# A change to a kernel

A Trainium2 kernel in raw Bass for eight cores. Each change is traced through the code before it is run; then its result is given, and at the end why.

## The inputs

From the reference program:

~~~python
D_MODEL = 1024
BATCH = 8
SEQ = 2048
DEPTH = 1
DEC_BATCH = 128
DEC_SEQ = 8
PAST_LEN = 16384
PAGE_SIZE = 128
MIX_DIM = D_MODEL
CONV_DIM = MIX_DIM // 2
CONV_HEADS = 8
CONV_W = 3
POOL_DIM = MIX_DIM - CONV_DIM
POOL_WINDOWS = (2, 4, 8, 16)
POOL_GROUPS = len(POOL_WINDOWS)
POOL_GDIM = POOL_DIM // POOL_GROUPS
POOL_HIST = max(POOL_WINDOWS) - 1
IN_DIM = 3 * CONV_DIM + POOL_DIM
D_FF = 2816
EPS = 1e-6
kernel_name = "hybrid_conv_pool_macaron_decode_step"
def setup_inputs(seed: int = 0) -> dict:
    key = jax.random.key(seed)
    ks = jax.random.split(key, 24)
    f = jnp.float32
    nrm = lambda k, shape, s: jax.random.normal(k, shape, f) * s
    return {
        "x_prompt": nrm(ks[0], (BATCH, SEQ, D_MODEL), 1.0),
        "x_sample": nrm(ks[1], (DEC_BATCH, DEC_SEQ, D_MODEL), 1.0),
        "state_conv": nrm(ks[2], (DEC_BATCH, CONV_W - 1, CONV_DIM), 0.5),
        "state_pool": nrm(ks[3], (DEC_BATCH, POOL_HIST, POOL_DIM), 1.0),
        "norm_ffn1": 1.0 + nrm(ks[4], (D_MODEL,), 0.05),
        "ffn1_gate": nrm(ks[5], (D_MODEL, D_FF), D_MODEL ** -0.5),
        "ffn1_up": nrm(ks[6], (D_MODEL, D_FF), D_MODEL ** -0.5),
        "ffn1_down": nrm(ks[7], (D_FF, D_MODEL), D_FF ** -0.5),
        "norm_mix": 1.0 + nrm(ks[8], (D_MODEL,), 0.05),
        "w_in": nrm(ks[9], (D_MODEL, IN_DIM), D_MODEL ** -0.5),
        "conv_w": nrm(ks[10], (CONV_W, CONV_DIM), CONV_W ** -0.5),
        "pool_w": nrm(ks[11], (POOL_GROUPS, POOL_GDIM, POOL_GDIM), POOL_GDIM ** -0.5),
        "pool_scale": 1.0 + nrm(ks[12], (POOL_DIM,), 0.05),
        "w_out": nrm(ks[13], (MIX_DIM, D_MODEL), MIX_DIM ** -0.5),
        "norm_ffn2": 1.0 + nrm(ks[14], (D_MODEL,), 0.05),
        "ffn2_gate": nrm(ks[15], (D_MODEL, D_FF), D_MODEL ** -0.5),
        "ffn2_up": nrm(ks[16], (D_MODEL, D_FF), D_MODEL ** -0.5),
        "ffn2_down": nrm(ks[17], (D_FF, D_MODEL), D_FF ** -0.5),
        "norm_final": 1.0 + nrm(ks[18], (D_MODEL,), 0.05),
    }
~~~

## The kernel

This version passes the check below. Parts that the changes do not touch are left out, as marked.

~~~python
import numpy as np
from collections import namedtuple
from contextlib import ExitStack
import concourse.bass as bass
import concourse.mybir as mybir
from concourse.bass_utils import run_bass_kernel_spmd
F32 = mybir.dt.float32
BF16 = mybir.dt.bfloat16
ALU = mybir.AluOpType
AF = mybir.ActivationFunctionType
NCORES = 8
D = 1024
DFF = 2816
KC = 8
TP = 2048
TS = 128
NTOK = TP + TS
NT = 17
SSEQ = 16
ST = 8
CONVD = 512
POOLD = 512
EPS = 1e-6
WINDOWS = (2, 4, 8, 16)
NPAIR = 11
STANDARD = frozenset((0, 11, 22, 33, 43))
BLOCKS = [[0], [1, 2], [3, 4], [5, 6], [7, 8], [9, 10]]
NHP = 2
MIX_ORDER = [0, 1, 2, 3, 4, 5, 6, 8, 7]
GU = namedtuple("GU", "n P jj tok0 N")
PR = namedtuple("PR", "n P mat m")
VV = namedtuple("VV", "P mat")
VC = namedtuple("VC", "P mat x")
MU = namedtuple("MU", "P x")
WC = namedtuple("WC", "P mat k")
TC = namedtuple("TC", "h k")
SG = namedtuple("SG", "n P")
DN = namedtuple("DN", "m blk tt dh")
DL = namedtuple("DL", "m blk i c0 N")
SQ = namedtuple("SQ", "n tt")
HP = namedtuple("HP", "n tt gi")
TR = namedtuple("TR", "n tt p")
FN = namedtuple("FN", "n tt")
FS = namedtuple("FS", "n tt")
WARM = namedtuple("WARM", "k")
PM = namedtuple("PM", "n g pr")
CV = namedtuple("CV", "n g i")
CA = namedtuple("CA", "n g i")
TB = namedtuple("TB", "n g i")
HL = namedtuple("HL", "n g i")
PX = namedtuple("PX", "n g pr")
HI = namedtuple("HI", "n g gi")
MP = namedtuple("MP", "n g pr")
CB = namedtuple("CB", "n g i")
PW = namedtuple("PW", "n g pr")
DT = namedtuple("DT", "n g gi")
WO = namedtuple("WO", "n g ti dh")
LW = namedtuple("LW", "P pch")
LM = namedtuple("LM", "what")
LD = namedtuple("LD", "what")
GB = namedtuple("GB", "k i")
def mix_tiles(g):
    return [16] if g == 8 else [2 * g, 2 * g + 1]
def spread(core, fill, lo, hi):
    out = []
    done = 0
    for i, c in enumerate(core):
        out.append(c)
        want = 0 if i < lo else len(fill) if i >= hi - 1 else (i - lo + 1) * len(fill) // (hi - lo)
        while done < want:
            out.append(fill[done])
            done += 1
    return out + fill[done:]
def pass_tiles(h):
    return list(range(8)) if h % 2 == 0 else list(range(8, 17))
class Plan:
    def __init__(self):
# ... lines 78 to 80 left out
        self.tr = 0
        self.mul_of = {}
        self.mul_at = {}
        self.prod_of = {}
# ... lines 85 to 90 left out
        self.pw_of = {}
        self.tail = []
        self.pending = []
        self.start()
        for h in (0, 1):
            self.half(h)
        self.n_prod1 = self.count.get(PR, 0)
        self.last_down(1)
        self.add((LD, "zero"))
        self.mixer()
        for h in (2, 3):
            self.half(h)
    def num(self, kind):
        self.count[kind] = self.count.get(kind, 0) + 1
        return self.count[kind] - 1
    def add(self, *us):
        for u in us:
            self.put(u)
    def put(self, u):
        kind = u[0]
        if kind in (VV, VC, MU, WC, TC, WARM, LW, LM, LD, GB):
            self.units.append(kind(*u[1:]))
            return
        if kind is PR:
            P, mat, m = u[1:]
            if m == 3:
                self.seq_of[P, mat] = len(self.seq_of)
            self.units.append(PR(self.num(PR), P, mat, m))
            self.prod_of[P, mat, m] = self.count[PR]
        elif kind is GU:
            self.units.append(GU(self.num(GU), *u[1:]))
            self.mul_of[u[1]] = self.count[GU]
            for tt in range(u[3] // 128, (u[3] + u[4]) // 128):
                self.mul_at[u[1], tt] = self.count[GU]
        elif kind is SG:
            self.sg_of[u[1]] = self.num(SG)
            self.units.append(SG(self.sg_of[u[1]], u[1]))
        elif kind in (DN, DL):
            self.units.append(kind(self.num(DN), *u[1:]))
            for P in u[1]:
                self.down_of[P] = self.count[DN]
        elif kind in (SQ, FS):
            self.norm_of[u[1]] = self.num(SQ)
            self.units.append(kind(self.norm_of[u[1]], u[1]))
        elif kind in (HP, FN):
# ... lines 136 to 143 left out
    def start(self):
        def gu(q, jj):
            return (GU, 0, jj, 256 * q, 256)
        def norm(tt):
            return (SQ, tt), (HP, tt, 0)
        self.add((GB, 0, 0), (WARM, 8), *norm(0), *norm(1))
        self.add((TR, 0, True), (TR, 1, True), (WARM, 2), *norm(2))
        self.add(gu(0, 0), (SQ, 3), (HP, 3, 0), (TR, 2, True))
        self.add(gu(0, 1), (TR, 3, True), *norm(4), (LW, 1, "g"))
        self.add(gu(1, 0), *norm(5), (TR, 4, True), (LW, 1, "u"))
        self.add(gu(1, 1), (TR, 5, True), *norm(6), (LW, 0, "d"))
        self.add(gu(2, 0), (TR, 6, True), *norm(7))
        self.add(gu(2, 1), (TR, 7, True), (LW, 2, "g"))
        self.add(gu(3, 0), gu(3, 1))
    def downs(self, h, pairs):
        blk = tuple(11 * h + p for p in pairs)
        return [(DN, blk, tt, dh) for tt in pass_tiles(h) for dh in range(2)]
    def strassen(self, P):
        core = [(PR, P, 0, 3), (PR, P, 0, 4), *self.tail, (PR, P, 0, 1), (PR, P, 0, 5), (VV, P, 0), (PR, P, 0, 2),
                (PR, P, 1, 3), (PR, P, 1, 4), (PR, P, 0, 6), (PR, P, 0, 7), (VC, P, 0, 22), (VC, P, 0, 11),
                (PR, P, 1, 1), (PR, P, 1, 5), (VV, P, 1), (MU, P, 12), (PR, P, 1, 2), (MU, P, 21)]
        self.tail = [(PR, P, 1, 6), (PR, P, 1, 7), (VC, P, 1, 22), (VC, P, 1, 11)]
        return core
    def standard(self, P, tok):
        core = [(GU, P, jj, tok + 512 * k, 512) for k in range(2) for jj in range(2)]
        core[1:1] = self.tail
        self.tail = []
        return core
    def half(self, h):
        B = NPAIR * h
        tok = 128 * pass_tiles(h)[0]
        h_strassen = any(B + q not in STANDARD for q in range(NPAIR))
        for p in range(NPAIR):
            P = B + p
            if P in STANDARD:
                core = self.standard(P, tok) if P else []
            else:
                core = self.strassen(P)
            if h % 2:
                core.append((SG, P))
            downs = self.pending
            if p % 2:
                n = len(downs) // 2 if p == 1 else len(downs) * 5 // 8
                downs, self.pending = downs[:n], downs[n:]
            else:
                self.pending = []
            if P == 43:
                self.finish(downs + core)
                return
            if p == 0:
                n = len([u for u in core if u[0] is not SG])
                core = spread(core[:n], downs[:11], n - 4, n) + core[n:] + downs[11:]
            elif p > 1 and p % 2 == 0:
                if P in STANDARD:
                    core = downs + core
                else:
                    core = spread(core, downs, 0, core.index((PR, P, 1, 5)))
            else:
                lo = core.index((PR, P, 1, 3)) if p > 1 and P not in STANDARD else 0
                core = spread(core, downs, lo, len(core) - 1)
            sums = []
            if p == 0 and h_strassen:
                i = max([k for k, u in enumerate(core) if u[0] is GU] + [-1]) + 1
                j = max(i - 4, 0)
                core[j:i] = [(TC, h, k) for k in range(3)] + core[j:i] + [(TC, h, k) for k in range(3, 5 + h % 2)]
            if p < 10 and (P + 1 not in STANDARD or (P + 1) % NPAIR and h_strassen):
                sums += [(WC, P + 1, mat, k) for k in ((5, 2) if P + 1 in STANDARD else (5, 2, 1, 7, 6))
                         for mat in range(2)]
            if p == 0:
                core = spread(core, sums, len(core) // 2, len(core) + 1)
            else:
                core = spread(core, sums, 4, len(core) - 2)
            core = spread(core, self.steps(h, p), 4, len(core) - 4)
            if P + 2 <= 43 and P not in (20, 21):
                late = [(LW, P + 2, "g"), (LW, P + 2, "u")]
                if P == 0:
                    late = [late[1], (LW, 1, "d"), (LW, 2, "d")]
                if P in STANDARD:
                    core += late
                else:
                    core.insert(next(k for k, u in enumerate(core) if u[:4] == (PR, P, 0, 5)), late[0])
                    core.insert(next(k for k, u in enumerate(core) if u[:4] == (PR, P, 1, 1)) + 1, late[1])
            if P == 20:
                core.append((LM, "early"))
            elif P == 21:
                i = 2 if P in STANDARD else next(k for k, u in enumerate(core) if u[:4] == (PR, P, 0, 5))
                core[i:i] = [(LM, "i0"), (LM, "i1")]
                core += self.tail
                self.tail = []
                core += [(LM, "i3p")]
            self.add(*core)
            blk = [b for b in BLOCKS if b[-1] == p]
            if blk:
                self.pending = self.downs(h, blk[0]) + [(LW, B + q + 3, "d") for q in blk[0]
                                                        if B + q + 3 <= 43 and B + q + 3 not in (22, 23, 24)]
    def steps(self, h, p):
        out = []
        if h == 0 and 1 <= p <= 9:
            out = [(SQ, p + 7), (HP, p + 7, 0), (TR, p + 7, False)]
        elif h == 1 and 1 <= p <= 8:
            out = [(SQ, p - 1), (HP, p - 1, 1), (TR, p - 1, False)]
            if p == 1:
                out = [(GB, 1, 1), (LD, "gbc2")] + out
        elif h == 2 and p == 0:
            out = [(SQ, 15), (HP, 14, 0), (TR, 14, False), (HP, 15, 0), (TR, 15, False)]
        elif h == 3 and 1 <= p <= 8:
            out = [(FS, p - 1), (FN, p - 1)]
            if p == 1:
                out = [(GB, 3, 1)] + out
        return out
    def finish(self, core):
        gu = [u for u in core if u[0] is GU]
        i = core.index(gu[2])
        rest = [u for u in core[i:] if u[0] is GU]
        sg = [u for u in core if u[0] is SG]
        self.add(*core[:i], *sg)
        downs = [u for u in self.downs(3, BLOCKS[-1])]
        first = downs[0:8]
        self.add(rest[0], *first[0:4], rest[1])
        order = first[4:] + downs[8:16]
        later = []
        k = 0
        for tt in (8, 9):
            later += [(k + 1, (FS, tt)), (k + 3, (FN, tt))]
            k += 1
        for j, u in enumerate(order):
            self.add(u)
            if u[3] == 1:
# ... lines 272 to 275 left out
        for w in later:
            self.add(w[1])
        for i, (c0, n) in enumerate(((0, 512), (512, 256), (768, 256))):
            self.add((DL, downs[0][1], i, c0, n))
    def last_down(self, h):
        core = self.pending
        self.pending = []
        self.add(*core)
    def conv(self, g, i):
        self.cv_of[g, i] = self.count.get(CV, 0)
        self.add((CV, g, i))
    def behind(self, g, i, *kinds):
        for kind in kinds:
            self.units.append(kind(self.cv_of[g, i], g, i))
    def halo(self, g, i):
        if g != 8:
            self.units.append(HL(4 * g + i, g, i))
    def pool_in(self, g, pr):
        self.pw_of[g, pr] = self.count.get(PW, 0)
        self.add((PW, g, pr))
    def pool_copy(self, g, pr):
        self.units.append(PX(self.pw_of[g, pr], g, pr))
    def mean(self, g, gi):
        n = self.num(DT)
        self.units.extend([DT(n, g, gi), HI(n, g, gi)])
    def maps(self, g):
        n = self.count.get(PM, 0)
        self.add((PM, g, 0), (PM, g, 1))
        self.units.extend([MP(n, g, 0), MP(n + 1, g, 1)])
        self.pm_of[g] = n + 2
    def out(self, g, ti, dh):
        self.add((WO, g, ti, dh))
        self.wo_of[g] = self.count[WO]
    def mixer(self):
        for k, g in enumerate(MIX_ORDER):
            before = MIX_ORDER[k - 1] if k else None
            tiles = mix_tiles(before) if k else []
            late = [8 + 3 * k + j for j in range(3)] if k < 3 else []
            final = k == len(MIX_ORDER) - 1
            if k == 0:
                self.halo(g, 0)
# ... lines 317 to 321 left out
            if k == 0:
                self.add((LM, "o"), (LD, "mixer_in"))
            if k and not final:
                self.pool_in(g, 0)
            self.behind(g, 0, CA, TB)
            if late:
                self.add((SQ, late[0]))
            if k and not final:
                self.pool_copy(g, 0)
            self.halo(g, 1)
            self.behind(g, 0, CB)
            if k and not final:
                self.pool_in(g, 1)
            self.conv(g, 1)
            if k:
                self.mean(g, 0)
            self.behind(g, 1, CA, TB)
            if late:
                self.add((HP, late[0], 1), (TR, late[0], False), (SQ, late[1]))
            if k:
                self.pool_copy(g, 1)
# ... lines 343 to 345 left out
            if k:
# ... lines 347 to 352 left out
                self.mean(g, 3)
            if len(tiles) > 1:
                self.out(before, 1, 0)
            if len(tiles) > 1:
                self.out(before, 1, 1)
            if late:
                self.add((HP, late[1], 1), (TR, late[1], False), (SQ, late[2]))
            self.conv(g, 2)
            if k == 0:
                self.pool_in(g, 0), self.pool_in(g, 1)
            if len(tiles) > 1:
                self.add((SQ, tiles[1]))
            self.behind(g, 2, CA, TB)
            if late:
                self.add((HP, late[2], 1), (TR, late[2], False))
            if k:
                self.add((HP, tiles[0], 0), (TR, tiles[0], False))
# ... lines 370 to 376 left out
            self.behind(g, 3, CA, TB)
            if len(tiles) > 1:
                self.add((HP, tiles[1], 0), (TR, tiles[1], False))
            self.behind(g, 3, CB)
            self.maps(g)
            if not final and MIX_ORDER[k + 1] != 8:
                self.halo(MIX_ORDER[k + 1], 0)
            if g == 8:
# ... lines 385 to 393 left out
def build_nc():
    nc = bass.Bass("TRN2", target_bir_lowering=False)
    def din(name, shape):
        return nc.dram_tensor(name, list(shape), F32, kind="ExternalInput").ap()
    def dout(name, shape):
        return nc.dram_tensor(name, list(shape), F32, kind="ExternalOutput").ap()
# ... lines 400 to 423 left out
    xres = nc.alloc_sbuf_tensor("xres", [128, NT, D], F32)
    hT = nc.alloc_sbuf_tensor("hT", [128, KC, NTOK], BF16)
    W = nc.alloc_sbuf_tensor("wts", [128, 24 * 1024], BF16)
    TX = nc.alloc_sbuf_tensor("tx", [128, 3072], F32)
    TXS = nc.alloc_sbuf_tensor("txs", [128, 512], F32)
    AT = nc.alloc_sbuf_tensor("at", [128, 3072], F32)
    aTs = nc.alloc_sbuf_tensor("ats", [128, 3, 2, 128], BF16)
    SCR = nc.alloc_sbuf_tensor("scr", [128, 4096], F32)
    hp = nc.alloc_sbuf_tensor("hp", [128, NHP, D], BF16)
    junk = nc.alloc_sbuf_tensor("junk", [128, D], BF16)
    gbc = nc.alloc_sbuf_tensor("gbc", [128, 2, D], F32)
    stt = nc.alloc_sbuf_tensor("stt", [128, 32], F32)
    nhalf = nc.alloc_sbuf_tensor("nhalf", [128, 1], F32)
    deps = nc.alloc_sbuf_tensor("deps_t", [128, 1], F32)
    cw = nc.alloc_sbuf_tensor("cw", [128, 16], F32)
    rc = nc.alloc_sbuf_tensor("rc", [128, 16], F32)
# ... lines 440 to 443 left out
    def sbuf(k):
        return SCR[:, 512 * k:512 * k + 512]
    def scratch(P, mat):
        k = 2 * (plan.seq_of[P, 0] // 2 % 2) if mat == 0 else 6
        return sbuf(k), sbuf(k + 1)
# ... lines 449 to 465 left out
    ps = [nc.alloc_psum_tensor("ps%d" % b, [128, 512], F32) for b in range(8)]
    plan = Plan()
    units = plan.units
    ffn_w = ((ffn1_gate, ffn1_up, ffn1_down), (ffn2_gate, ffn2_up, ffn2_down))
    CELL = {("p", i): 10 + i for i in range(4)}
    CELL.update({("o", i): 16 + i for i in range(8)})
    for i, cells in enumerate(((0, 1, 2), (3, 4, 5), (6, 14, 15), (7, 8, 9))):
        CELL.update(zip((("B", i), ("C", i), ("u", i)), cells))
    def cell(nm, i):
        return W[:, CELL[nm, i] * 1024:(CELL[nm, i] + 1) * 1024]
    def slot_no(P, mat):
        return (2 * P + mat) % 5 if P < 22 else (2 * (P - 23) + mat) % 5
    def w_base(P, mat):
        return (10 + 2 * mat) * 1024 if P == 22 else 3584 * slot_no(P, mat)
    def raw(P, mat):
        return W[:, w_base(P, mat):w_base(P, mat) + 2048].rearrange("p (j k f) -> p j k f", j=2, k=8)
    def blkw(P, mat, k):
        return W[:, w_base(P, mat) + 512 * k:w_base(P, mat) + 512 * (k + 1)]
    def wd(P):
        return W[:, 18432 + 2048 * (P % 3):18432 + 2048 * (P % 3 + 1)].rearrange("p (j d) -> p j d", j=2)
    W_OF = {1: 4, 2: 5, 3: 0, 4: 3, 5: 6, 6: 2, 7: 1}
    W_SUM = {1: (0, 3, ALU.add, 4), 2: (2, 3, ALU.add, 5), 5: (0, 1, ALU.add, 6), 6: (0, 2, ALU.subtract, 2),
             7: (3, 1, ALU.subtract, 1)}
    W_ORDER = (5, 2, 1, 7, 6)
    def tok_blk(h, k, half):
        t0 = 128 * pass_tiles(h)[0] + 512 * half
        return hT[:, 4 * k:4 * k + 4, t0:t0 + 512]
    def rhs_of(h, m):
        if m in (1, 6, 7):
            return tx[:, (1, 6, 7).index(m), :, :]
        return {2: tok_blk(h, 0, 0), 3: tok_blk(h, 0, 1), 4: tok_blk(h, 1, 0), 5: tok_blk(h, 1, 1)}[m]
    def stat(n, j):
        return stt[:, (n % 4) * 4 + j:(n % 4) * 4 + j + 1]
    def geom(g):
        if g == 8:
            return True, TP, TS, SSEQ, ST, 15
        return False, g * 256, 256, 1, 256, 16
    def v3(ap, s):
        return ap.rearrange("p (s t) -> p s t", s=s)
    def psh(h):
        return ps[h][:, 0:256]
    def p_ext(g, gi):
        if g == 8:
            return pexts[:, gi, :].rearrange("p (s e) -> p s e", s=SSEQ)
        return pext[:, gi, :].rearrange("p (s e) -> p s e", s=1)
    def v_ext(g, n, i):
        if g == 8:
            return vexts[:, i, :].rearrange("p (s e) -> p s e", s=SSEQ)
        return vext[:, n % 2, :].rearrange("p (s e) -> p s e", s=1)
    PB = (4, 7)
# ... lines 516 to 522 left out
    LASTMIX = plan.count[CV]
# ... lines 524 to 532 left out
    TC_NO = {}
    for u in units:
        if type(u) is TC:
            TC_NO[u.h, u.k] = len(TC_NO) + 1
    WC_NO = {}
    for u in units:
# ... lines 539 to 541 left out
    for u in units:
        if type(u) in (DN, WO, DL):
            res_no[u] = len(res_no) + 1
    res_at = {}
    done_of = {}
    for u in units:
        if type(u) in (DN, WO):
            tt = u.tt if type(u) is DN else mix_tiles(u.g)[u.ti]
            done_of[tt] = res_no[u]
        elif type(u) in (SQ, FS):
# ... lines 552 to 554 left out
    for u in units:
        if type(u) in (DN, WO, DL):
# ... lines 557 to 559 left out
            seen_bank[bk] = res_no[u]
    mixbase = {g: k for k, g in enumerate(MIX_ORDER)}
    with ExitStack() as es:
        def sem(name):
            return es.enter_context(nc.semaphore(name))
        s_id, s_gate, s_up, s_down, s_tr = sem("s_id"), sem("s_gate"), sem("s_up"), sem("s_down"), sem("s_tr")
        s_prod, s_sample = sem("s_prod"), sem("s_sample")
        s_cub, s_pin, s_map, s_out = sem("s_cub"), sem("s_pin"), sem("s_map"), sem("s_out")
        a_silu, a_sq, a_tr = sem("a_silu"), sem("a_sq"), sem("a_tr")
        a_copy, a_s12, a_s11, a_sam = sem("a_copy"), sem("a_s12"), sem("a_s11"), sem("a_sam")
        a_c, a_b, a_tb, a_halo, a_keep = sem("a_c"), sem("a_b"), sem("a_tb"), sem("a_halo"), sem("a_keep")
        a_pext, a_hist, a_map, a_last = sem("a_pext"), sem("a_hist"), sem("a_map"), sem("a_last")
        v_init, v_mul, v_res, v_norm, v_tr = sem("v_init"), sem("v_mul"), sem("v_res"), sem("v_norm"), sem("v_tr")
        v_v, v_c, v_mp, v_mc, v_sam = sem("v_v"), sem("v_c"), sem("v_mp"), sem("v_mc"), sem("v_sam")
        v_tc, v_wc = sem("v_tc"), sem("v_wc")
        v_cu, v_conv, v_mix, v_mean, v_gbc, v_last = (sem("v_cu"), sem("v_conv"), sem("v_mix"), sem("v_mean"),
                                                      sem("v_gbc"), sem("v_last"))
# ... lines 577 to 595 left out
        for u in units:
            if type(u) is LW:
                mat = "gud".index(u.pch)
                key = ("d", u.P % 3) if mat == 2 else slot_no(u.P, mat)
                if u.P == 22 and mat < 2:
# ... lines 601 to 616 left out
        def hp_slot(n):
            return hp[:, hp_no[n] % NHP, :]
        def wait_hp_free(e, n):
            k = hp_no[n] - NHP
            if k >= 0 and order_hp[k] in tr_unit:
                o = order_hp[k]
                if tr_unit[o].p is None:
                    e.wait_ge(q_tr[tr_wait[o][0]], tr_wait[o][1])
                else:
                    e.wait_ge(s_tr, tr_unit[o].p + 1)
        def wait_hT(e, n):
            if tr_unit[n].p is None:
                e.wait_ge(q_tr[tr_wait[n][0]], tr_wait[n][1])
            elif tr_unit[n].p % 2 == 0:
                e.wait_ge(a_tr, tr_unit[n].p // 2 + 1)
            else:
                e.wait_ge(v_tr, tr_unit[n].p // 2 + 1)
        def wait_used(e, P, mat):
            if mat == 2:
                e.wait_ge(s_down, plan.down_of[P])
            elif P in STANDARD:
                e.wait_ge((s_gate, s_up)[mat], plan.mul_of[P])
            else:
                e.wait_ge(s_prod, products[P, mat, 7])
            if mat < 2 and P in plan.sg_of:
                e.wait_ge(s_sample, plan.sg_of[P] + 1)
        def wait_raw(e, P, mat):
            if P == 0 and mat < 2:
                e.wait_ge(q_piece["gu"[mat], 0], 16)
                e.wait_ge(q_piece["gu"[mat], 1], 16)
            elif P == 22 and mat < 2:
                e.wait_ge(q_p22[mat], 16)
            elif mat == 2:
                e.wait_ge(q_wd[P % 3], 16 * loads_of[P, 2])
            else:
                e.wait_ge(q_ring[slot_no(P, mat)], 16 * loads_of[P, mat])
        @block.sync
        def _(e):
            def load_x(tt):
                e.dma_start(out=xres[:, tt, :], in_=xp[tt * 128:(tt + 1) * 128, :] if tt < 16 else xs[:, :]).then_inc(
                    q_x[tt], 16)
            def load_gbc(k, i, g_ap):
                e.dma_start(out=gbc[:, i, :], in_=g_ap.partition_broadcast(128)).then_inc(q_gbc[k], 16)
# ... lines 660 to 672 left out
            for u in units:
# ... lines 674 to 677 left out
                elif type(u) is LD and u.what == "gbc2":
                    e.wait_ge(v_norm, max(hp_no[k] for k in norm1_no.values()) + 1)
                    load_gbc(2, 0, norm_ffn2)
                elif type(u) is LD and u.what == "gbc3":
                    e.wait_ge(v_norm, max(hp_no[k] for k in normm_no.values()) + 1)
                    load_gbc(3, 1, norm_final)
                elif type(u) is LD and u.what == "mixer_in":
# ... lines 685 to 707 left out
        def _(e):
            def load(src, dst, done):
                e.dma_start(out=dst, in_=src.rearrange("j p f -> p j f")).then_inc(done, 16)
            def cells(c0, n):
                return W[:, c0 * 1024:(c0 + n) * 1024].rearrange("p (j f) -> p j f", j=n)
            def piece(pch, j):
                mat = "gu".index(pch)
                load(ffn_w[0][mat][j:j + 1], W[:, w_base(0, mat) + 1024 * j:w_base(0, mat) + 1024 * (j + 1)].rearrange(
                    "p (j f) -> p j f", j=1), q_piece[pch, j])
            def pair_load(P, mat):
                p = P % NPAIR
                src = ffn_w[P // 22][mat][2 * p:2 * p + 2]
                if mat == 2:
                    load(src, wd(P), q_wd[P % 3])
                else:
                    load(src, W[:, w_base(P, mat):w_base(P, mat) + 2048].rearrange("p (j f) -> p j f", j=2),
                         q_p22[mat] if P == 22 else q_ring[slot_no(P, mat)])
            def root(n):
                e.wait_ge(a_sq, n + 1)
                e.tensor_tensor(out=stat(n, 1), in0=stat(n, 0), in1=deps[:, :], op=ALU.add).then_inc(p_add, 1)
                e.wait_ge(p_add, n + 1)
                e.tensor_tensor(out=stat(n, 2), in0=stat(n, 1), in1=nhalf[:, :], op=ALU.pow).then_inc(p_root, 1)
# ... lines 730 to 746 left out
            for u in units:
                if type(u) in (SQ, FS) and u.n > 3:
                    root(u.n)
                elif type(u) is LW:
                    mat = "gud".index(u.pch)
                    if mat == 2 and u.P in (22, 23, 24):
                        e.wait_ge(s_out, plan.count[WO])
                    elif u.P == 23:
                        e.wait_ge(s_cub, 3 * LASTMIX)
                    elif u.P == 24:
                        e.wait_ge(s_gate, plan.mul_of[22])
                        e.wait_ge(s_up, plan.mul_of[22])
                    elif before_in[u.P, mat] is not None:
                        if u.P == 25 and mat == 0:
                            e.wait_ge(s_out, plan.count[WO])
# ... lines 762 to 774 left out
                    wait_used(e, 21, 0)
                    wait_used(e, 21, 1)
                    load(w_in[3:12:4], cells(7, 3), q_mix[3])
                    load(w_in[12:16], cells(10, 4), q_mixp)
                elif type(u) is LM and u.what == "o":
                    e.wait_ge(s_down, DN1)
                    e.wait_ge(v_sam, SG1)
                    load(w_out[0:8], cells(16, 8), q_mixo)
                elif type(u) is LM and u.what == "first2":
                    e.wait_ge(s_pin, plan.count[PW])
                    pair_load(22, 0)
                    pair_load(22, 1)
                elif type(u) is LD and u.what == "mixer_in":
                    e.wait_ge(s_down, DN1)
                    e.dma_start(out=poolw[:, :, :], in_=pool_w.rearrange("p (g d) -> p g d", g=4)).then_inc(q_pool, 16)
                elif type(u) is PR and u.m == 4:
                    q = plan.seq_of[u.P, u.mat]
                    s3, s4 = scratch(u.P, u.mat)
                    e.wait_ge(a_copy, 2 * q + 2)
                    e.tensor_tensor(out=s3, in0=s3, in1=s4, op=ALU.add).then_inc(p_w, 1)
                elif type(u) is WC and u.mat == 0:
                    a, b, op, o = W_SUM[u.k]
                    wait_raw(e, u.P, 0)
                    if u.k in (6, 7):
                        e.wait_ge(p_wc, WC_NO[u.P, 0, 2 if u.k == 6 else 5])
                    e.tensor_tensor(out=blkw(u.P, 0, o), in0=blkw(u.P, 0, a), in1=blkw(u.P, 0, b),
                                    op=op).then_inc(p_wc, 1)
                elif type(u) is PW:
                    sample, tok0, N, S, T, H = geom(u.g)
                    L = H + T
                    for gi in (2 * u.pr, 2 * u.pr + 1):
                        w = WINDOWS[gi]
                        cur = p_ext(u.g, gi)
                        bufs = [v3(Sa[:, 0:S * L], S), v3(Sb[:, 0:S * L], S)]
                        fin = v3(wsum[:, gi, 0:N], S)
                        e.wait_ge(a_pext, 4 * mixbase[u.g] + gi + 1)
                        if sums:
                            e.wait_ge(p_sum, sums)
                        lo, sh, k = 0, 1, 0
                        while 2 * sh < w:
                            e.tensor_tensor(out=bufs[k % 2][:, :, lo + sh:L], in0=cur[:, :, lo + sh:L],
                                            in1=cur[:, :, lo:L - sh], op=ALU.add).then_inc(p_sum, 1)
                            sums += 1
                            e.wait_ge(p_sum, sums)
                            cur = bufs[k % 2]
                            lo, sh, k = lo + sh, 2 * sh, k + 1
                        if mixbase[u.g]:
                            e.wait_ge(v_mean, dt_no[MIX_ORDER[mixbase[u.g] - 1], gi] + 1)
                        e.tensor_tensor(out=fin, in0=cur[:, :, H:L], in1=cur[:, :, H - sh:L - sh],
                                        op=ALU.add).then_inc(p_sum, 1)
                        sums += 1
            for i in range(3):
                e.wait_ge(a_last, i + 1)
                e.tensor_tensor(out=stt[:, 19 + i:20 + i], in0=stt[:, 16 + i:17 + i],
                                in1=deps[:, :] if i == 0 else stt[:, 18 + i:19 + i], op=ALU.add).then_inc(p_last, 1)
                e.wait_ge(p_last, i + 1)
            e.tensor_tensor(out=stt[:, 22:23], in0=stt[:, 21:22], in1=nhalf[:, :], op=ALU.pow).then_inc(p_last, 1)
        sum_of = {}
        k = 0
        for u in units:
            if type(u) is PW:
                for gi in (2 * u.pr, 2 * u.pr + 1):
                    k += gi + 1
                    sum_of[u.g, gi] = k
        @block.scalar
        def _(e):
            e.wait_ge(p_init, 1)
            e.activation(out=stt[:, 31:32], in_=nhalf[:, :], func=AF.Silu)
            strassen_before = 0
            standard_before = 0
            for u in units:
                if type(u) in (SQ, FS):
                    if u.n < NT:
                        e.wait_ge(q_x[u.tt], 16)
                    else:
                        e.wait_ge(v_res, res_at[u.n])
# ... lines 851 to 854 left out
                    e.activation(out=junk[:, :], in_=xres[:, u.tt, :], func=AF.Square,
                                 accum_out=stat(u.n, 0)).then_inc(a_sq, 1)
                elif type(u) is TR and u.p is not None and u.p % 2 == 0:
                    e.wait_ge(s_tr, u.p + 1)
                    e.activation(out=hT[:, :, u.tt * 128:(u.tt + 1) * 128],
                                 in_=ps[tr_bank[0]][:, :].bitcast(BF16).rearrange("p (a b) -> p a b", a=KC),
                                 func=AF.Copy).then_inc(a_tr, 1)
                elif type(u) is GU:
                    e.wait_ge(s_gate, u.n + 1)
                    if u.n >= 2:
                        e.wait_ge(v_mul, u.n - 1)
# ... lines 866 to 873 left out
                elif type(u) is PR and u.m in (3, 4):
                    q = plan.seq_of[u.P, u.mat]
                    S = q // 2
# ... lines 877 to 884 left out
                    e.activation(out=scratch(u.P, u.mat)[u.m - 3], in_=ps[2 * u.mat + u.m - 3][:, :],
                                 func=AF.Copy).then_inc(a_copy, 1)
                elif type(u) is PR and u.mat == 0 and u.m in (5, 2):
                    S = plan.seq_of[u.P, 0] // 2
# ... lines 889 to 895 left out
                    if x:
                        strassen_before = 2 * S + 2
                elif type(u) is VC and u.mat == 0:
                    q = plan.seq_of[u.P, 0]
                    buf = scratch(u.P, 0)[u.x == 22]
# ... lines 901 to 919 left out
                elif type(u) is CV:
                    N = geom(u.g)[2]
# ... lines 922 to 925 left out
                elif type(u) is TB:
# ... lines 927 to 937 left out
                    e.activation(out=v3(tb, S), in_=ve[:, :, 2:2 + T], func=AF.Copy,
                                 scale=cw[:, u.i * 3 + 2:u.i * 3 + 3]).then_inc(a_tb, 1)
                    if not sample:
                        e.activation(out=vhalo[:, u.i, :], in_=ve[:, 0, T:T + 2], func=AF.Copy).then_inc(a_keep, 1)
                elif type(u) is PX:
                    sample, tok0, N, S, T, H = geom(u.g)
                    e.wait_ge(s_pin, u.n + 1)
# ... lines 945 to 958 left out
                elif type(u) is MP:
                    N = geom(u.g)[2]
# ... lines 961 to 982 left out
        def _(e):
# ... lines 984 to 991 left out
            def wait_aT(P):
                if P - 3 in plan.down_of:
                    e.wait_ge(s_down, plan.down_of[P - 3])
                if P in (22, 23, 24):
                    e.wait_ge(q_st[0], 16)
                    e.wait_ge(q_st[1], 16)
            for u in units:
# ... lines 999 to 1002 left out
                elif type(u) is HP:
# ... lines 1004 to 1006 left out
                    e.scalar_tensor_tensor(out=hp_slot(u.n), in0=xres[:, u.tt, :], scalar=stat(u.n, 2),
                                           in1=gbc[:, u.gi, :], op0=ALU.mult, op1=ALU.mult).then_inc(v_norm, 1)
                elif type(u) is TR and u.p is not None and u.p % 2 == 1:
                    e.wait_ge(s_tr, u.p + 1)
                    e.tensor_copy(out=hT[:, :, u.tt * 128:(u.tt + 1) * 128],
                                  in_=ps[tr_bank[1]][:, :].bitcast(BF16).rearrange("p (a b) -> p a b", a=KC)
                                  ).then_inc(v_tr, 1)
                elif type(u) is GU:
                    t0 = u.tok0 % 1024
                    e.wait_ge(a_silu, u.n + 1)
                    e.wait_ge(s_up, u.n + 1)
                    wait_aT(u.P)
                    e.tensor_tensor(out=aT[:, u.P % 3, u.jj, t0:t0 + u.N], in0=sbuf(4 + u.n % 2)[:, 0:u.N],
                                    in1=ps[2 * (u.n % 2) + 1][:, 0:u.N], op=ALU.mult).then_inc(v_mul, 1)
                elif type(u) is TC:
                    tiles = [t for t in pass_tiles(u.h) if u.k == 5 or t < 16]
                    norms = norm1_no if u.h < 2 else norm2_no
                    for tt in tiles:
                        wait_hT(e, norms[tt])
                    if u.k < 3 and (11 * u.h - 1, 1, 7) in products:
                        e.wait_ge(s_prod, products[11 * u.h - 1, 1, 7])
                    if u.h == 2:
                        e.wait_ge(s_out, plan.count[WO])
                        e.wait_ge(q_st[2], 16)
                    if u.k in (3, 4):
                        e.wait_ge(s_gate, plan.mul_of[11 * u.h])
                        e.wait_ge(s_up, plan.mul_of[11 * u.h])
                        e.wait_ge(v_tc, TC_NO[u.h, 2])
                    b11, b12 = tok_blk(u.h, 0, 0), tok_blk(u.h, 0, 1)
                    b21, b22 = tok_blk(u.h, 1, 0), tok_blk(u.h, 1, 1)
                    if u.k == 5:
                        b1, b2 = hT[:, 0:4, TP:NTOK], hT[:, 4:8, TP:NTOK]
                        e.tensor_tensor(out=txs[:, 0, :, :], in0=b1, in1=b2, op=ALU.subtract)
                        e.tensor_tensor(out=txs[:, 1, :, :], in0=b2, in1=b1, op=ALU.subtract).then_inc(v_tc, 1)
                    else:
                        out, in0, in1, op = ((tx[:, 0, :, :], b11, b22, ALU.add), (tx[:, 1, :, :], b11, b12, ALU.add),
                                             (tx[:, 2, :, :], b21, b22, ALU.add), (b12, b12, b22, ALU.subtract),
                                             (b21, b21, b11, ALU.subtract))[u.k]
                        e.tensor_tensor(out=out, in0=in0, in1=in1, op=op).then_inc(v_tc, 1)
                elif type(u) is WC and u.mat == 1:
                    a, b, op, o = W_SUM[u.k]
                    wait_raw(e, u.P, 1)
                    if u.k in (6, 7):
                        e.wait_ge(v_wc, WC_NO[u.P, 1, 2 if u.k == 6 else 5])
                    e.tensor_tensor(out=blkw(u.P, 1, o), in0=blkw(u.P, 1, a), in1=blkw(u.P, 1, b),
                                    op=op).then_inc(v_wc, 1)
                elif type(u) is VV:
                    q = plan.seq_of[u.P, u.mat]
                    s3 = scratch(u.P, u.mat)[0]
# ... lines 1056 to 1058 left out
                elif type(u) is VC:
# ... lines 1060 to 1069 left out
                    if u.mat == 1:
                        S = q // 2
# ... lines 1072 to 1076 left out
                elif type(u) is MU:
                    S = plan.seq_of[u.P, 1] // 2
# ... lines 1079 to 1172 left out
        def _(e):
            def warm(k):
                for _ in range(8 * k):
                    e.matmul(ps[5][:, 0:128], lhsT=idb[:, :], rhs=idb[:, :], start=True, stop=True)
            def wait_down_weights(blk):
                for P in blk:
                    wait_raw(e, P, 2)
# ... lines 1180 to 1184 left out
            for u in units:
                if type(u) is WARM:
                    warm(u.k)
                elif type(u) is TR and u.p is not None:
                    e.wait_ge(v_norm, hp_no[u.n] + 1)
                    if u.p >= 2:
# ... lines 1191 to 1198 left out
                    ins.then_inc(s_tr, 1)
                elif type(u) is GU:
                    norms = norm1_no if u.P < 22 else norm2_no
                    if u.jj == 0:
                        for tt in range(u.tok0 // 128, (u.tok0 + u.N) // 128):
                            wait_hT(e, norms[tt])
                    for mat, done, freed in ((0, s_gate, a_silu), (1, s_up, v_mul)):
                        bank = 2 * (u.n % 2) + mat
                        if u.P == 0:
# ... lines 1208 to 1228 left out
                elif type(u) is PR:
# ... lines 1230 to 1237 left out
                    if u.m in (1, 6, 7, 3, 4):
                        e.wait_ge(v_tc, TC_NO[h, {1: 0, 6: 1, 7: 2, 3: 3, 4: 4}[u.m]])
                    if u.m in (3, 4):
                        if u.mat in last_q:
                            e.wait_ge(v_c, 2 * last_q[u.mat] + 2)
                        e.wait_ge(a_silu, standard)
                        e.wait_ge(v_mul, standard)
                    elif u.m == 1:
                        if q:
                            e.wait_ge(v_v, q)
                        else:
                            e.wait_ge(a_tr, 4)
                        if samples:
                            e.wait_ge(v_sam, samples)
                        if u.P >= 22:
                            e.wait_ge(a_map, 4 * len(MIX_ORDER))
                        strassen += 1
                        last_q[u.mat] = q
                    elif u.m in (5, 2):
                        e.wait_ge(a_copy, 2 * q + (1 if u.m == 5 else 2))
                    elif u.mat == 0:
                        e.wait_ge(a_s12, q + (1 if u.m == 7 else 2))
                    else:
                        e.wait_ge(v_mp, q - 1 + (1 if u.m == 7 else 2))
                    for k in range(4):
                        ins = e.matmul(ps[bank][:, :],
                                       lhsT=blkw(u.P, u.mat, W_OF[u.m])[:, 128 * k:128 * (k + 1)],
                                       rhs=rhs_of(h, u.m)[:, k, :], start=(u.m in (3, 4, 1) and k == 0),
                                       stop=(k == 3), skip_group_check=True)
                    ins.then_inc(s_prod, 1)
                elif type(u) is SG:
                    norms = norm1_no if u.P < 22 else norm2_no
                    wait_hT(e, norms[16])
                    if strassen:
                        e.wait_ge(v_v, strassen)
                    if samples:
                        e.wait_ge(v_sam, samples)
                    if u.P >= 22:
                        e.wait_ge(a_map, 4 * len(MIX_ORDER))
                    B1, B2 = hT[:, 0:4, TP:NTOK], hT[:, 4:8, TP:NTOK]
                    if u.P not in STANDARD:
                        e.wait_ge(v_tc, TC_NO[u.P // NPAIR, 5])
                    for mat in range(2):
                        if u.P in STANDARD:
                            wait_raw(e, u.P, mat)
                        else:
                            e.wait_ge((p_wc, v_wc)[mat], WC_NO[u.P, mat, 2])
                            e.wait_ge((p_wc, v_wc)[mat], WC_NO[u.P, mat, 5])
                        for j in range(2):
                            c0 = 256 * mat + 128 * j
                            for kc in range(KC):
                                if u.P in STANDARD:
                                    w, t = raw(u.P, mat)[:, j, kc, :], hT[:, kc, TP:NTOK]
                                elif kc < 4:
# ... lines 1292 to 1300 left out
                elif type(u) in (DN, DL):
# ... lines 1302 to 1305 left out
                    else:
                        for P in u.blk:
                            if P in STANDARD:
                                e.wait_ge(v_mul, plan.mul_at[P, tt])
                            else:
# ... lines 1311 to 1316 left out
                    mm = [(P, j) for P in u.blk for j in range(2)]
                    for k, (P, j) in enumerate(mm):
                        if tt == 16:
                            a = aTs[:, P % 3, j, :]
                        else:
                            a = aT[:, P % 3, j, tt % 8 * 128:(tt % 8 + 1) * 128]
                        ins = e.matmul(ps[bank_of[u]][:, 0:n], lhsT=a, rhs=wd(P)[:, j, c0:c0 + n], start=(k == 0),
                                       stop=(k == len(mm) - 1))
                    ins.then_inc(s_down, 1)
                elif type(u) is CV:
                    sample, tok0, N, S, T, H = geom(u.g)
                    for tt in mix_tiles(u.g):
                        if u.i == 0:
                            wait_hT(e, normm_no[tt])
                    for j, nm in enumerate(("C", "u", "B")):
                        c = 3 * u.n + j
                        h = c % 4
# ... lines 1334 to 1346 left out
                        ins.then_inc(s_cub, 1)
                elif type(u) is PW:
                    sample, tok0, N, S, T, H = geom(u.g)
                    if u.n < 2:
# ... lines 1351 to 1391 left out
_NC_CACHE = {}
def kernel(x_prompt, x_sample, state_conv, state_pool,
# ... lines 1394 to 1398 left out
    def by_column(w):
        w = f32(w)
        return np.ascontiguousarray(w.reshape(KC, 128, w.shape[1] // 128, 128).transpose(2, 1, 0, 3)).reshape(-1, 128, D)
    def by_row(w):
        return f32(w).reshape(-1, 128, D)
# ... lines 1404 to 1411 left out
    def by_channel(s, width):
        s = s.reshape(SSEQ, -1, 4, 128).transpose(3, 2, 0, 1)
        s = np.pad(s, ((0, 0), (0, 0), (0, 0), (0, width - s.shape[3])))
        return np.ascontiguousarray(s).reshape(128, 4 * SSEQ * width)
    in_maps = []
    for c in range(NCORES):
# ... lines 1418 to 1422 left out
        in_maps.append(m)
    if "nc" not in _NC_CACHE:
        _NC_CACHE["nc"] = build_nc()
    nc = _NC_CACHE["nc"]
# ... lines 1427 to 1440 left out
~~~

## The check

Each version is built for the chip and then run in the instruction-level simulator with its race detector on. The run must end, and the outputs must be finite and agree with the reference within bounds. A version can fail by a data race, a semaphore race, a deadlock, NaN or inf, wrong values, a read of memory that it has not written, or a refusal by the build. The simulator fills memory that was never written with NaN and refuses most reads of bytes that still belong to an earlier tile.

## Change 1, to the kernel above

~~~diff
--- before.py
+++ after.py
@@ -113,7 +113,7 @@
             return
         if kind is PR:
             P, mat, m = u[1:]
-            if m == 3:
+            if m == 4:
                 self.seq_of[P, mat] = len(self.seq_of)
             self.units.append(PR(self.num(PR), P, mat, m))
             self.prod_of[P, mat, m] = self.count[PR]
@@ -159,9 +159,9 @@
         blk = tuple(11 * h + p for p in pairs)
         return [(DN, blk, tt, dh) for tt in pass_tiles(h) for dh in range(2)]
     def strassen(self, P):
-        core = [(PR, P, 0, 3), (PR, P, 0, 4), *self.tail, (PR, P, 0, 1), (PR, P, 0, 5), (VV, P, 0), (PR, P, 0, 2),
-                (PR, P, 1, 3), (PR, P, 1, 4), (PR, P, 0, 6), (PR, P, 0, 7), (VC, P, 0, 22), (VC, P, 0, 11),
-                (PR, P, 1, 1), (PR, P, 1, 5), (VV, P, 1), (MU, P, 12), (PR, P, 1, 2), (MU, P, 21)]
+        core = [(PR, P, 0, 4), (PR, P, 0, 3), (PR, P, 0, 1), *self.tail, (PR, P, 0, 5), (VV, P, 0), (PR, P, 0, 2),
+                (PR, P, 1, 4), (PR, P, 1, 3), (PR, P, 1, 1), (PR, P, 0, 6), (PR, P, 0, 7), (VC, P, 0, 22),
+                (VC, P, 0, 11), (PR, P, 1, 5), (VV, P, 1), (MU, P, 12), (PR, P, 1, 2), (MU, P, 21)]
         self.tail = [(PR, P, 1, 6), (PR, P, 1, 7), (VC, P, 1, 22), (VC, P, 1, 11)]
         return core
     def standard(self, P, tok):
@@ -192,20 +192,20 @@
                 return
             if p == 0:
                 n = len([u for u in core if u[0] is not SG])
-                core = spread(core[:n], downs[:11], n - 4, n) + core[n:] + downs[11:]
+                core = spread(core[:n], downs[:11], n - 3, n) + core[n:] + downs[11:]
             elif p > 1 and p % 2 == 0:
                 if P in STANDARD:
                     core = downs + core
+                elif p == 2:
+                    core = spread(core, downs, 1, len(core) - 1)
                 else:
                     core = spread(core, downs, 0, core.index((PR, P, 1, 5)))
+            elif p == 1 and P not in STANDARD:
+                core = downs[:2] + spread(core, downs[2:], 0, len(core) - 1)
             else:
-                lo = core.index((PR, P, 1, 3)) if p > 1 and P not in STANDARD else 0
+                lo = core.index((PR, P, 1, 3)) if P not in STANDARD else 0
                 core = spread(core, downs, lo, len(core) - 1)
             sums = []
-            if p == 0 and h_strassen:
-                i = max([k for k, u in enumerate(core) if u[0] is GU] + [-1]) + 1
-                j = max(i - 4, 0)
-                core[j:i] = [(TC, h, k) for k in range(3)] + core[j:i] + [(TC, h, k) for k in range(3, 5 + h % 2)]
             if p < 10 and (P + 1 not in STANDARD or (P + 1) % NPAIR and h_strassen):
                 sums += [(WC, P + 1, mat, k) for k in ((5, 2) if P + 1 in STANDARD else (5, 2, 1, 7, 6))
                          for mat in range(2)]
@@ -214,6 +214,10 @@
             else:
                 core = spread(core, sums, 4, len(core) - 2)
             core = spread(core, self.steps(h, p), 4, len(core) - 4)
+            if p == 0 and h_strassen:
+                self.token_sums(h, core)
+            elif p == 1 and h_strassen and h % 2:
+                core.insert(4, (TC, h, 5))
             if P + 2 <= 43 and P not in (20, 21):
                 late = [(LW, P + 2, "g"), (LW, P + 2, "u")]
                 if P == 0:
@@ -222,7 +226,7 @@
                     core += late
                 else:
                     core.insert(next(k for k, u in enumerate(core) if u[:4] == (PR, P, 0, 5)), late[0])
-                    core.insert(next(k for k, u in enumerate(core) if u[:4] == (PR, P, 1, 1)) + 1, late[1])
+                    core.insert(next(k for k, u in enumerate(core) if u[:4] == (PR, P, 1, 5)) + 1, late[1])
             if P == 20:
                 core.append((LM, "early"))
             elif P == 21:
@@ -236,6 +240,16 @@
             if blk:
                 self.pending = self.downs(h, blk[0]) + [(LW, B + q + 3, "d") for q in blk[0]
                                                         if B + q + 3 <= 43 and B + q + 3 not in (22, 23, 24)]
+    def token_sums(self, h, core):
+        gus = [k for k, u in enumerate(core) if u[0] is GU]
+        if not gus:
+            core[0:0] = [(TC, h, k) for k in (0, 2, 4, 1, 3)]
+            return
+        core.insert(gus[3] + 1, (TC, h, 3))
+        core.insert(gus[3], (TC, h, 1))
+        core.insert(gus[2] + (gus[3] - gus[2]) // 2 + 1, (TC, h, 4))
+        core.insert(gus[2], (TC, h, 2))
+        core.insert(gus[1] + (gus[2] - gus[1]) // 2 + 1, (TC, h, 0))
     def steps(self, h, p):
         out = []
         if h == 0 and 1 <= p <= 9:
@@ -787,7 +801,7 @@
                 elif type(u) is LD and u.what == "mixer_in":
                     e.wait_ge(s_down, DN1)
                     e.dma_start(out=poolw[:, :, :], in_=pool_w.rearrange("p (g d) -> p g d", g=4)).then_inc(q_pool, 16)
-                elif type(u) is PR and u.m == 4:
+                elif type(u) is PR and u.m == 3:
                     q = plan.seq_of[u.P, u.mat]
                     s3, s4 = scratch(u.P, u.mat)
                     e.wait_ge(a_copy, 2 * q + 2)
@@ -799,7 +813,7 @@
                         e.wait_ge(p_wc, WC_NO[u.P, 0, 2 if u.k == 6 else 5])
                     e.tensor_tensor(out=blkw(u.P, 0, o), in0=blkw(u.P, 0, a), in1=blkw(u.P, 0, b),
                                     op=op).then_inc(p_wc, 1)
-                elif type(u) is PW:
+                elif type(u) is PX:
                     sample, tok0, N, S, T, H = geom(u.g)
                     L = H + T
                     for gi in (2 * u.pr, 2 * u.pr + 1):
@@ -832,7 +846,7 @@
         sum_of = {}
         k = 0
         for u in units:
-            if type(u) is PW:
+            if type(u) is PX:
                 for gi in (2 * u.pr, 2 * u.pr + 1):
                     k += gi + 1
                     sum_of[u.g, gi] = k
@@ -1029,9 +1043,10 @@
                         e.wait_ge(s_out, plan.count[WO])
                         e.wait_ge(q_st[2], 16)
                     if u.k in (3, 4):
-                        e.wait_ge(s_gate, plan.mul_of[11 * u.h])
-                        e.wait_ge(s_up, plan.mul_of[11 * u.h])
-                        e.wait_ge(v_tc, TC_NO[u.h, 2])
+                        read = plan.mul_of[11 * u.h] - (0 if u.k == 3 else 4 if u.h == 0 else 2)
+                        e.wait_ge(s_gate, read)
+                        e.wait_ge(s_up, read)
+                        e.wait_ge(v_tc, TC_NO[u.h, 1 if u.k == 3 else 2])
                     b11, b12 = tok_blk(u.h, 0, 0), tok_blk(u.h, 0, 1)
                     b21, b22 = tok_blk(u.h, 1, 0), tok_blk(u.h, 1, 1)
                     if u.k == 5:
@@ -1254,7 +1269,7 @@
                         strassen += 1
                         last_q[u.mat] = q
                     elif u.m in (5, 2):
-                        e.wait_ge(a_copy, 2 * q + (1 if u.m == 5 else 2))
+                        e.wait_ge(a_copy, 2 * q + (2 if u.m == 5 else 1))
                     elif u.mat == 0:
                         e.wait_ge(a_s12, q + (1 if u.m == 7 else 2))
                     else:
~~~

### Trace

1. Hunks in order.
   - `put`: `seq_of` is set at `m == 4`.
   - `strassen`: product 4 goes before 3, (0,1) before the tail, and (1,1) before (0,6).
   - `half`: new `spread` limits for p = 0 and 2, and p = 1 puts two downs in front. The TC block moves to `token_sums`, TC 5 moves to p = 1, and the second `late` load goes behind (1,5).
   - `token_sums`: TC order 0, 2, 4, 1, 3, touching tx, hT and `v_tc`.
   - GpSimd: the s3+s4 add moves to `m == 3`, and the window sums and `sum_of` move to PX.
   - Vector TC: new `s_gate`, `s_up` and `v_tc` thresholds.
   - PE: the `a_copy` thresholds of m = 5 and 2 are swapped.

2. `seq_of`. The first unit of each (P, mat) is now m = 4, so the key exists before m = 3, VV or VC needs it. The numbering stays (P,0) = 2S, (P,1) = 2S+1, because (P,0,4) still precedes (P,1,4).

3. `a_copy`. ScalarE copies `ps[2 * u.mat + u.m - 3]` at units 4 then 3. For q = 0, a_copy = 1 means bank 1 (m = 4) is copied, and 2 means bank 0 (m = 3).
   - Does m = 5 accumulate on a bank not yet copied? The old wait `1 if u.m == 5` identified m = 5 with the bank of m = 3. The new value is 2q+2, the copy of m = 3.
   - m = 2 takes the bank of m = 4 and waits for 2q+1, which is that copy.
   - The GpSimd add waits `a_copy, 2 * q + 2`, so both scratch halves are present, and it now sits at the later unit. `p_w` still counts in q order.

4. PSUM flags. `start=(u.m in (3, 4, 1) and k == 0)` still opens each bank. Products 5, 2, 6 and 7 follow with the bits set, which the Trainium skill describes as accumulation. TensorE matmuls complete in program order by the skill's TensorE page, so moving (0,1) between (0,3) and the tail changes no group: the tail works in mat 1's banks, 4 and 3 of mat 0 in banks 0 and 1.

5. The m = 1 bank, shared by both matrices. (P,0,1) waits `v_v, q` = 2S, so VV(P-1,1) is done, and that unit lies in the previous block. (P,1,1) waits 2S+1, meaning VV(P,0), which precedes it in the list. VV(P,0) needs (P,0,1) and the add, both earlier. Nothing waits forward here.

6. Bank reuse by 4 and 3. The PE waits `v_c, 2 * last_q[u.mat] + 2`. For S = 3, mat 0: last_q = 4, threshold 10; VC(P-1,0) are numbers 9 and 10, ahead of the tail. For mat 1: last_q = 5, threshold 12, the tail's VCs, which precede (P,1,4). `last_q` is set at m = 1, still after 4 and 3 of the same matrix. Scratch 7 of mat 1 is ordered by this wait through the product itself, scratch 6 also needs ScalarE's own wait; mat 0 alternates pairs and its P+2 use waits for VC numbers beyond VC(P,1). ScalarE's own waits at 877-884 are left out.

7. Loads. For P+2 below 22, `late[0]` (P+2, gate) takes slot (2P+4)%5, last used by (P-1,1), whose product 7, where P-1 is not standard, is in the tail, and the tail is still before (P,0,5). `late[1]` takes the slot of (P,0); its wait needs (P,0,7), which now precedes (1,5). Had it stayed behind (1,1) it would have stood before (0,7); the hunk moves it.

8. `token_sums`, h = 0. The core of P = 0 has no GU, so TCs 0, 2, 4, 1, 3 come first. TC_NO: 0→1, 2→2, 4→3, 1→4, 3→5.
   - `mul_of[0]` = 8. TC 4 writes b21, chunks 4-7 of tokens 0..511, read by GUs 0..3; its threshold is 8-4 = 4.
   - TC 3 writes b12, tokens 512..1023, threshold 8.
   - Other readers: TC 2 reads b21, and TC 4 waits TC_NO[2]. TC 1 reads b12, and TC 3 waits TC_NO[1] = 4.
   - Could TC 0 need altered bytes? It reads b11 and b22, which no TC writes.

9. `token_sums`, h = 1. The core begins GU, tail, GU, then GU, GU with downs between. Insertions run from the highest index down, giving TC0, TC2, GU2, TC4, TC1, GU3, TC3 in that relative order. Even with adjacent GUs, TC4 lands at gus[3], in front of TC1. The threshold for TC 4 is mul_of[11]-2, the two GUs of the first 512 tokens; TC 3 needs all four. Each TC's wait refers to a GU before it in the list. TC 0..2 overwrite tx after `products[10,1,7]`, in the tail, which is at index 1 onward, ahead of gus[1]. h = 2 and 3 run alike; at h = 2 there is no tail and `pending` is empty.

10. PE side of the sums: m = 4 waits TC_NO 4, m = 3 waits TC_NO 3, and 1, 6, 7 wait theirs. Products 5 and 2 read b22 and b11, untouched. All thresholds follow unit order, so the numbering adapts.

11. TC 5. At p = 1 of odd h it is inserted at index 4; SG(12) stands at the end of that core and waits `TC_NO[.., 5]`. SG(11) is standard and reads hT, not txs. Tile 16's transpose comes in h = 0, p = 9 for h = 1. Closed.

12. Downs. p = 1 puts two in front, p = 2 spreads to len-1. aT slot P%3 needs `down_of[P-3]`: P = 3 needs block [0], finished within p = 2. P = 13 needs block [9,10], all placed at p = 0 of h = 1. The wd loads still follow their downs in the list.

13. PX. The fields g and pr exist on PX. The sums wait `a_pext`, which ScalarE raises at PX, so moving them later shifts roots and the `first2` loads ahead; the roots wait on earlier SQs, the `first2` loads on `s_pin`. `sum_of` adds gi+1 per window: 1, 2, 3, 4 adds for windows 2, 4, 8, 16, matching the loop. DT(g,0) follows PX(g,0) in the printed part. The placements at 317-321, 343-352 and 370-393 are partly left out.

14. Weighing. PE waits at 1230-1237 are left out; a raw-weight wait bound to m = 3 there would matter, but nothing printed shows one. The riskiest new access is TC 4 overwriting b21 while later GUs still run, closed by `e.wait_ge(s_gate, read)`, `e.wait_ge(s_up, read)` and `v_tc` of TC 2. No fault was found in the printed lines, so the forecast is a pass.

Verdict before the run: it passes the check (chance of passing: 85 in 100).

### Result

The version passed the check.

## Why change 1 passed

A near version failed with a data race:

~~~text
PsumBankConflict: PSUM bank conflict (core 0): Activation READ(ps0) and the earlier PE WRITE(ps0) both use PSUM bank 0, partitions 0-31, and nothing orders them: the earlier instruction is PE instruction #294 and engine Activation is only synchronized with PE instructions through #284.
Prior Instruction I-8064 :  PE Matmult out=[dt.float32@ps0_set:[[512, 128], [1, 512]]] in=[dt.bfloat16@hT_set+15744:[[17408, 128], [1, 512]], dt.bfloat16@wts_set+10624:[[24576, 128], [1, 128]]] start_tensor_calc=False stop_tensor_calc=True tile_size=(128, 128) tile_position=(0, 0)  update:S[s_prod]++1
[cut]
~~~

From that version to this one:

~~~diff
--- before.py
+++ after.py
@@ -114,5 +114,5 @@
         if kind is PR:
             P, mat, m = u[1:]
-            if m == 3:
+            if m == 4:
                 self.seq_of[P, mat] = len(self.seq_of)
             self.units.append(PR(self.num(PR), P, mat, m))
@@ -802,5 +802,5 @@
                     e.wait_ge(s_down, DN1)
                     e.dma_start(out=poolw[:, :, :], in_=pool_w.rearrange("p (g d) -> p g d", g=4)).then_inc(q_pool, 16)
-                elif type(u) is PR and u.m == 4:
+                elif type(u) is PR and u.m == 3:
                     q = plan.seq_of[u.P, u.mat]
                     s3, s4 = scratch(u.P, u.mat)
@@ -814,5 +814,5 @@
                     e.tensor_tensor(out=blkw(u.P, 0, o), in0=blkw(u.P, 0, a), in1=blkw(u.P, 0, b),
                                     op=op).then_inc(p_wc, 1)
-                elif type(u) is PW:
+                elif type(u) is PX:
                     sample, tok0, N, S, T, H = geom(u.g)
                     L = H + T
@@ -847,5 +847,5 @@
         k = 0
         for u in units:
-            if type(u) is PW:
+            if type(u) is PX:
                 for gi in (2 * u.pr, 2 * u.pr + 1):
                     k += gi + 1
@@ -1044,7 +1044,8 @@
                         e.wait_ge(q_st[2], 16)
                     if u.k in (3, 4):
-                        e.wait_ge(s_gate, plan.mul_of[11 * u.h])
-                        e.wait_ge(s_up, plan.mul_of[11 * u.h])
-                        e.wait_ge(v_tc, TC_NO[u.h, 2])
+                        read = plan.mul_of[11 * u.h] - (0 if u.k == 3 else 4 if u.h == 0 else 2)
+                        e.wait_ge(s_gate, read)
+                        e.wait_ge(s_up, read)
+                        e.wait_ge(v_tc, TC_NO[u.h, 1 if u.k == 3 else 2])
                     b11, b12 = tok_blk(u.h, 0, 0), tok_blk(u.h, 0, 1)
                     b21, b22 = tok_blk(u.h, 1, 0), tok_blk(u.h, 1, 1)
@@ -1269,5 +1270,5 @@
                         last_q[u.mat] = q
                     elif u.m in (5, 2):
-                        e.wait_ge(a_copy, 2 * q + (1 if u.m == 5 else 2))
+                        e.wait_ge(a_copy, 2 * q + (2 if u.m == 5 else 1))
                     elif u.mat == 0:
                         e.wait_ge(a_s12, q + (1 if u.m == 7 else 2))
~~~

The easiest place to break is the accumulation of product 5 onto bank 0. `strassen` now issues product 4 before 3, and ScalarE copies them in that order from `ps[2 * u.mat + u.m - 3]`: bank 1 first, then bank 0. So `a_copy` at 2q+1 means bank 1 is copied, and 2q+2 means bank 0 is too. `e.wait_ge(a_copy, 2 * q + (2 if u.m == 5 else 1))` therefore holds product 5 until bank 0 has been copied.

The near version kept `(1 if u.m == 5 else 2)`. The message's PE write fits that: `hT_set+15744` is 7·2176+512, the last chunk of product 5's operand in the first half, and `wts_set+10624` is 2·3584+6·512+384, block 6 of slot 2, which with bank 0 and an instruction number as low as #294 is P = 1, mat 0, q = 0. At count 1 only bank 1 had been copied. ScalarE's read of `ps0` is the copy of product 3: the ten PE instructions after #284 up to #294 are product 1's four matmuls, one down unit's two and product 5's four, so #284, the last one ScalarE is synchronized with, is the last matmul of product 3. The earlier kernel was safe because product 3 was copied first.

The deciding rule, from the message and the PSUM page, is that two engines' accesses to one bank and quadrant must be ordered.

On a chip. No chip run of this version is shown, and a pass in the simulator leaves that open.

The trace in hindsight. The forecast was right. Step 3 decided it: it matched counts 1 and 2 to banks 1 and 0, and product 5 to bank 0. Recounted: thresholds 10 and 12 in step 6, slots in step 7, 8 and 4 GUs in step 8, adds 1 to 4 in step 13.

Step 6 left ScalarE's own waits open, step 13 rested on unseen `a_pext` increments and placements, and step 14 left PE waits open. The pass settles these for the simulator. Step 14 named the TC 4 overwrite as riskiest; the run that failed broke at the step 3 wait instead.

To carry over. When two producers that share one counting semaphore swap issue order, recompute for each consumer which count stands for its own bank, and swap the thresholds with the order.
